# A change to a kernel

A Trainium2 kernel in raw Bass. Each change is traced through the code before it is run; then its result is given, and at the end why.

## The inputs

From the reference program:

~~~python
D_MODEL = 1024
BATCH = 1
SEQ = 512
DEPTH = 1
GRID_W = 64
CTX_LEN = 256
HEAD_DIM = 64
BRANCH_W = 256
N_BRANCH = 4
A_HQ = 4
A_HKV = 2
C_HQ = 4
C_HKV = 2
WINDOW = 128
Q_BLOCK = 128
F_GROUPS = 4
F_GROUP_W = 64
G_HEADS = 4
G_DK = 64
G_DV = 64
G_CHUNK = 32
N_EXPERTS = 16
N_GROUPS = 4
EXPERTS_PER_GROUP = N_EXPERTS // N_GROUPS
TOP_K = 2
D_EXPERT = 256
ROPE_THETA = 10000.0
EPS = 1e-6
MOD_CHUNKS = 6
IN_WIDTHS = (
    A_HQ * HEAD_DIM, A_HKV * HEAD_DIM, A_HKV * HEAD_DIM,
    F_GROUPS * F_GROUP_W,
    C_HQ * HEAD_DIM, C_HKV * HEAD_DIM, C_HKV * HEAD_DIM,
    G_HEADS * G_DK, G_HEADS * G_DK, G_HEADS * G_DK,
    G_HEADS * G_DV, G_HEADS * G_DV,
    N_BRANCH * D_MODEL,
)
IN_SPLITS = tuple(int(v) for v in np.cumsum(IN_WIDTHS)[:-1])
IN_COLS = int(sum(IN_WIDTHS))
kernel_name = 'hybrid_gated_branch_dit_trunk'
_drawn_inputs = setup_inputs
def setup_inputs(seed: int = 0) -> dict:
    key = jax.random.key(seed)
    ks = jax.random.split(key, 24)
    f32 = jnp.float32
    def nrm(k, shape, fan_in, gain=1.0):
        return jax.random.normal(k, shape, f32) * (gain * fan_in ** -0.5)
    def gain_vec(k, shape):
        return 1.0 + 0.05 * jax.random.normal(k, shape, f32)
    return {
        'x': jax.random.normal(ks[0], (BATCH, SEQ, D_MODEL), f32),
        'c': jax.random.normal(ks[1], (BATCH, D_MODEL), f32),
        'ctx': jax.random.normal(ks[2], (BATCH, CTX_LEN, D_MODEL), f32),
        'c_ctx': jax.random.normal(ks[3], (D_MODEL,), f32),
        'mod_w': nrm(ks[4], (DEPTH, D_MODEL, MOD_CHUNKS * D_MODEL), D_MODEL, 0.5),
        'mod_b': 0.01 * jax.random.normal(ks[5], (DEPTH, MOD_CHUNKS * D_MODEL), f32),
        'norm1_g': gain_vec(ks[6], (DEPTH, D_MODEL)),
        'norm2_g': gain_vec(ks[7], (DEPTH, D_MODEL)),
        'w_in': nrm(ks[8], (DEPTH, D_MODEL, IN_COLS), D_MODEL),
        'qnorm_a': gain_vec(ks[9], (DEPTH, HEAD_DIM)),
        'knorm_a': gain_vec(ks[10], (DEPTH, HEAD_DIM)),
        'qnorm_c': gain_vec(ks[11], (DEPTH, HEAD_DIM)),
        'knorm_c': gain_vec(ks[12], (DEPTH, HEAD_DIM)),
        'sink_c': 0.5 * jax.random.normal(ks[13], (DEPTH, C_HQ), f32),
        'hgrn_lb_logits': 0.5 * jax.random.normal(ks[14], (2, DEPTH, G_HEADS * G_DK), f32),
        'hgrn_onorm_g': gain_vec(ks[15], (DEPTH, G_DV)),
        'w_branch': nrm(ks[16], (DEPTH, N_BRANCH, BRANCH_W, D_MODEL), BRANCH_W),
        'w_out': nrm(ks[17], (DEPTH, D_MODEL, D_MODEL), D_MODEL),
        'router_w': nrm(ks[18], (D_MODEL, N_EXPERTS), D_MODEL),
        'router_b': 0.01 * jax.random.normal(ks[19], (N_EXPERTS,), f32),
        'moe_w1': nrm(ks[20], (DEPTH, N_EXPERTS, D_MODEL, D_EXPERT), D_MODEL),
        'moe_w3': nrm(ks[21], (DEPTH, N_EXPERTS, D_MODEL, D_EXPERT), D_MODEL),
        'moe_w2': nrm(ks[22], (DEPTH, N_EXPERTS, D_EXPERT, D_MODEL), D_EXPERT),
    }
def setup_inputs(seed=0):
    import zlib
    import numpy as np
    out = dict(_drawn_inputs(seed))
    spreads = {}
    factors = {'ctx': 3.568,
     'qnorm_a': 7.944,
     'knorm_a': 8.0,
     'qnorm_c': 7.936,
     'knorm_c': 7.038,
     'sink_c': 8.0,
     'hgrn_onorm_g': 4.815}
    for name, (base, spread) in spreads.items():
        noise = np.random.default_rng([zlib.crc32(name.encode()), seed]).standard_normal(out[name].shape)
        drawn = base * np.exp(spread * noise) if base else spread * noise
        out[name] = jnp.asarray(drawn.astype(out[name].dtype))
    for name, factor in factors.items():
        out[name] = (out[name] * factor).astype(out[name].dtype)
    return out
~~~

## The kernel

This version passes the check below. Parts that the changes do not touch are left out, as marked.

~~~python
from contextlib import ExitStack
import numpy as np
import concourse.bass as bass
from concourse import mybir
ALU = mybir.AluOpType
ACT = mybir.ActivationFunctionType
AX = mybir.AxisListType
F32 = mybir.dt.float32
P = 128
D = 1024
KD = D // P
SEQ, CTX = 512, 256
# ... lines 13 to 19 left out
NE, NG = 16, 4
FE = 256
GATE0 = 2560
EPS = 1e-6
SCALE = HD ** -0.5
NEG = -1e30
CW = 512
RING = 3
GRID_W = 64
TABLE = ["ident", "tri_fw", "tri_bw", "rem_fw", "rem_bw", "win_prev", "win_next", "before", "ones", "iota"]
IND = len(TABLE) * P
LOW = IND + NCH
DFT = LOW + 16
TOK = DFT + 256
EOFF = TOK + 2 * XT
# ... lines 35 to 42 stand in the diff
def proj_groups():
    out = []
    for n, load in enumerate(LOADS):
        if load[0] != "in":
            continue
        c = load[1]
        if c == 1:
            out += [(n, c, "feat", ft) for ft in range(2)] + [(n, c, "tok", t) for t in range(XT)]
        else:
            out += [(n, c, "tok", t) for t in [4, 5, 0, 1, 2, 3]]
    return out
def gate_steps():
    return [(b, half, j, LOADS.index(("gate", b, half))) for b in GATE_ORDER for half in range(2) for j in range(4)]
def gate_bank(g):
# ... lines 57 to 65 left out
def build(nc, A, out):
    ctx = ExitStack()
    with ctx:
        def sb(name, shape):
            return ctx.enter_context(nc.sbuf_tensor(name, shape, F32))
        def sem(name):
            return ctx.enter_context(nc.semaphore(name))
# ... lines 73 to 77 left out
        cond = sb("cond", [P, KD, 2])
# ... lines 79 to 90 left out
        gate = sb("gate", [P, XT, NE])
# ... lines 92 to 97 left out
        arena = sb("arena", [P, 49152])
        def region(at, *shape):
            n = int(np.prod(shape))
            v = arena[:, at:at + n]
            if len(shape) == 1:
                return v
            names = "abcd"[:len(shape)]
            return v.rearrange(f"p ({' '.join(names)}) -> p {' '.join(names)}", **dict(zip(names, shape)))
        SLOT = (KD + 2) * CW
        R_RING, R_HT, R_HC, R1 = 0, 15360, 19456, 21504
        R_YT, R_QK, R_V, R_G = 27648, 31744, 36352, 37888
        ring = region(R_RING, RING, KD + 2, CW)
        hT = region(R_HT, KD, SEQ)
        hcT = region(R_HC, KD, CTX)
        xin = region(R1, NT, D)
        yT = region(R_YT, NB, 2, SEQ)
        fuT = yT[:, 1]
        qk = region(R_QK, NT, 12, HD)
        v = region(R_V, NT, BW)
        gf = region(R_G, NT, 512)
        kout = gf
        gv = region(R_G + 3072, NT, BW)
        qinT = region(R_G + 4608, XT, 4, P)
        H = region(R_G + 6656, 4, 18, HD)
        kinT = [region(R_RING + (1 + t // 2) * SLOT + KD * CW + (t % 2) * 4 * P, 4, P) for t in range(XT)]
        gq = region(R_YT, XT, BW)
        gg = region(R_YT + 2048, XT, BW)
        yG = gg
        hf, hlog, hrem, hcum, hncum = (region(R1 + a * 512, 512) for a in range(5))
        hk = region(R1 + 2560, 2, 512)
        egate = region(R1 + 3584, XT, BW)
        lb, omlb = region(R1 + 4608, 512), region(R1 + 5120, 512)
        Vexp = region(R1, 2, 4, NCH, HD)
        attT = region(R1 + 2048, 2, 2, 2, P)
# ... lines 132 to 138 stand in the diff
        kT = region(R_G + 2048, 2, SEQ + CTX)
        Pr = region(R1, 2, 768)
        PT = region(R1 + 1536, 2, 768)
        dftL = region(R1, 2, XT, SEQ)
        gcs = region(R1 + 4096, XT, 512)
        merged = region(R_G + 6656, KD, SEQ)
        th = region(R_HC, 2, SEQ)
        gtmp = region(R_HC + 1024, 2, SEQ)
        m2bc = region(R1, D)
        mcast = region(R1 + 1024, KD, P)
        junk = region(R1 + 4096, D)
        m5bc = region(R1 + 5120, D)
        xr = region(R_QK, XT, D)
        xn2 = region(R_YT, XT, D)
        h2T = hT
        hg = region(R_HT, 2, D)
        hgT = region(R_HT + 2048, KD, P)
        PICKS = 4
        pick = region(R_HT + 3072, PICKS * XT * P // 2).bitcast(mybir.dt.bfloat16).rearrange("p (a t n) -> p a t n", a=PICKS, t=XT)
        ys = region(R_YT, 2, D)
        sl = region(R_YT + 2048, 2 * P)
        aT = region(R_YT + 2304, 2, P)
        a_tok = region(R_YT + 2560, 2 * P)
        yg = [region(a, 2, D) for a in (R_G + 6656, R_G + 6656 + 2 * D, R_HT, R1)]
        WE = KD * FE
        at1 = [R_G, 0, SLOT, 2 * SLOT]
        w13 = [region(a, 2, KD, FE) for a in at1]
        w2 = [[region(a, D), region(b, D)] for a, b in
              ((R_G + 2 * WE, R_G + 2 * WE + D), (R1 + 2048, R1 + 3072), (2 * WE, SLOT + 2 * WE), (2 * SLOT + 2 * WE, R_V))]
        rt = region(R_HC, 2048)
        masks = region(R_HC + 1280, P).bitcast(mybir.dt.bfloat16).rearrange("p (a n) -> p a n", a=2)
        selb = region(R_HC + 1408, XT * NE // 2).bitcast(mybir.dt.bfloat16)
        ps = ctx.enter_context(nc.psum_tensor("ps", [P, 8, 512], F32))
        def const(name):
            i = TABLE.index(name) * P
            return tab[:, i:i + P]
        ident = const("ident")
        rows_in, table_in, small_in = sem("rows_in"), sem("table_in"), sem("small_in")
        x_in = [sem(f"x_in{t}") for t in range(NT)]
        ring_in = [sem(f"ring_in{i}") for i in range(RING)]
# ... lines 179 to 184 stand in the diff
        a1_ready, ssq_done, xn_done = sem("a1_ready"), sem("ssq_done"), sem("xn_done")
        xT_done, cT_done, hT_x, hT_c = sem("xT_done"), sem("cT_done"), sem("hT_x"), sem("hT_c")
        pj_mm, pj_done, qk_zero = sem("pj_mm"), sem("pj_done"), sem("qk_zero")
        lb_zero, lb_exp, dve_step, act_step, pool_step = sem("lb_zero"), sem("lb_exp"), sem("dve_step"), sem("act_step"), sem("pool_step")
        f_ready, log_ready, cum_done, ex_ready, kq_ready = sem("f_ready"), sem("log_ready"), sem("cum_done"), sem("ex_ready"), sem("kq_ready")
        qkinT_done, qinT_ready, kinT_ready, hgrn1_done = sem("qkinT_done"), sem("qinT_ready"), sem("kinT_ready"), sem("hgrn1_done")
        vexp_ready, kv_done, state_step = sem("vexp_ready"), sem("kv_done"), sem("state_step")
        att_done, attm_ready, o_done, o_read, yG_ready = sem("att_done"), sem("attm_ready"), sem("o_done"), sem("o_read"), sem("yG_ready")
        fgc_done, gcs_ready, yF_done, yF_ready = sem("fgc_done"), sem("gcs_ready"), sem("yF_done"), sem("yF_ready")
        qk_norm, rope_done = sem("qk_norm"), sem("rope_done")
        qkT_mm, qkT_ready = sem("qkT_mm"), sem("qkT_ready")
        sc_done, neg_ready, p_ready, ps_ready, pt_mm, pt_act, pt_dve, pv_done, y_copied = (
            sem("sc_done"), sem("neg_ready"), sem("p_ready"), sem("ps_ready"), sem("pt_mm"), sem("pt_act"), sem("pt_dve"),
            sem("pv_done"), sem("y_copied"))
        yT_mm, yT_ready = sem("yT_mm"), sem("yT_ready")
        silu_q = sem("silu_q")
        gate_mm, th_ready, gm_ready, merged_add = sem("gate_mm"), sem("th_ready"), sem("gm_ready"), sem("merged_add")
        mod_ready, mcast_ready, mbc_mm, mbc_ready = sem("mod_ready"), sem("mcast_ready"), sem("mbc_mm"), sem("mbc_ready")
        wo_mm, wo_add, ssq2, xn2_done, x2T_mm, h2T_act, h2T_dve, masks_ready = (
            sem("wo_mm"), sem("wo_add"), sem("ssq2"), sem("xn2_done"), sem("x2T_mm"), sem("h2T_act"), sem("h2T_dve"), sem("masks_ready"))
        rt_mm, rt_exp, gate_ready = sem("rt_mm"), sem("rt_exp"), sem("gate_ready")
        xs_done, pos_mm, route_ready, slot_step = sem("xs_done"), sem("pos_mm"), sem("route_ready"), sem("slot_step")
        pick_ready, pick_mm, tok_ready, tok_step = sem("pick_ready"), sem("pick_mm"), sem("tok_ready"), sem("tok_step")
        hg_in = [sem(f"hg_in{i}") for i in range(2)]
        ys_out = [sem(f"ys_out{i}") for i in range(2)]
        yg_in = [[sem(f"yg_in{t}_{c}") for c in range(2)] for t in range(XT)]
        hg_mm, hgT_act, hgT_dve = sem("hg_mm"), sem("hgT_act"), sem("hgT_dve")
        a_mm, aT_ready, tokb_ready = sem("a_mm"), sem("aT_ready"), sem("tokb_ready")
        h_mm, silu_ready, a_done, y_mm, ys_done = sem("h_mm"), sem("silu_ready"), sem("a_done"), sem("y_mm"), sem("ys_done")
        shift_done = sem("shift_done")
        add_done, gather_go = sem("add_done"), sem("gather_go")
        root_ask, root_done = sem("root_ask"), sem("root_done")
        groups = proj_groups()
        units = attention_units()
        NU = len(units)
        order1 = [4, 5, 0, 1, 2, 3]
        fw_tiles, bw_tiles = [4, 5, 0, 1, 2, 3], [5, 4, 3, 2, 1, 0]
        def last_group(chunk):
            return max(g for g, x in enumerate(groups) if x[1] == chunk) + 1
        def ring_value(n):
            return sum((48 if LOADS[m][1] in (0, 2) else 32) if LOADS[m][0] == "gate" else 16 for m in range(n % RING, n + 1, RING))
        def used_value(n):
# ... lines 227 to 235 stand in the diff
            with eng.If(n > 0):
                with eng.Fori(1, n + 1) as r:
                    body(r)
        def over_experts(eng, body):
            body(0, 0)
            with eng.Fori(0, NE // 4 - 1) as i:
                for o in range(1, 5):
                    body(i, o)
            for o in range(1, 4):
                body(NE // 4 - 1, o)
        def is_last(i, o):
            return isinstance(i, int) and 4 * i + o == NE - 1
        def nth(r, i, o, period=1):
# ... lines 249 to 253 left out
        def _(sp):
            mw = A["mod_w"][0].rearrange("(k p) c -> p k c", p=P)
            wi = A["w_in"][0].rearrange("(k p) c -> p k c", p=P)
            wo = A["w_out"][0].rearrange("(k p) c -> p k c", p=P)
            def load(n):
                if n >= RING:
                    sp.wait_ge(ring_used[n % RING], used_value(n - RING))
                what, c = LOADS[n][0], LOADS[n][1]
                dst, ready = ring[:, n % RING, 0:KD, :], ring_in[n % RING]
                if what == "gate":
                    half = LOADS[n][2]
                    at = GATE0 + c * D + half * CW
                    sp.dma_start(dst, wi[:, :, at:at + CW]).then_inc(ready, 16)
                    wbr = A["w_branch"][0, c][:, half * CW:(half + 1) * CW]
                    if c in (0, 2):
                        for a in range(2):
                            sp.dma_start(ring[a * HD:(a + 1) * HD, n % RING, KD:KD + 2, :],
                                         wbr[a * 2 * HD:(a + 1) * 2 * HD, :].rearrange("(j p) n -> p j n", j=2)).then_inc(ready, 16)
                    else:
                        sp.dma_start(ring[:, n % RING, KD:KD + 2, :], wbr.rearrange("(k p) n -> p k n", p=P)).then_inc(ready, 16)
                else:
                    src = {"mod": mw, "in": wi, "out": wo}[what]
                    sp.dma_start(dst, src[:, :, c * CW:(c + 1) * CW]).then_inc(ready, 16)
# ... lines 277 to 284 left out
            for n in range(3):
                load(n)
# ... lines 287 to 289 left out
            for t in range(NT):
                sp.dma_start(xin[:, t], xs[t] if t < XT else cs[t - XT]).then_inc(x_in[t], 16)
                if t == 1:
                    load(3)
            sp.dma_start(rope[:, :, :, :], A["rope"].rearrange("(t p) f -> p t f", p=P)
                         .rearrange("p t (a f) -> p t a f", a=2)).then_inc(small_in, 16)
            for i, name in enumerate(["qnorm_a", "knorm_a", "qnorm_c", "knorm_c"]):
                sp.dma_start(gain4[:, i], A[name].partition_broadcast(P).rearrange("q a d -> q (a d)")).then_inc(small_in, 16)
            sp.dma_start(onorm[:, :], A["hgrn_onorm_g"].partition_broadcast(P).rearrange("q a d -> q (a d)")).then_inc(small_in, 16)
            sp.dma_start(sink[:, :], A["sink_c"].partition_broadcast(P).rearrange("q a d -> q (a d)")).then_inc(small_in, 16)
            sp.dma_start(rbias[:, :], A["router_b"].partition_broadcast(P)).then_inc(small_in, 16)
            sp.dma_start(rw[:, :, :], A["router_w"].rearrange("(k p) e -> p k e", p=P)).then_inc(small_in, 16)
            for n in range(4, 6):
                load(n)
            sp.wait_ge(xT_done, KD)
            sp.wait_ge(cT_done, KD)
            sp.dma_start(lb, A["hgrn_lb_logits"].partition_broadcast(P).rearrange("q a b d -> q (a b d)")).then_inc(small_in, 16)
            second_gate = LOADS.index(("gate", 3, 1))
            for n in range(6, second_gate):
                load(n)
            sp.wait_ge(yG_ready, XT)
# ... lines 311 to 320 stand in the diff
                sp.dma_start(w13[q][:, 1], A["moe_w3"][0, e].rearrange("e (k p) f -> p (e k) f", p=P)).then_inc(moe_in[q], 16)
                for f in range(2):
                    sp.dma_start(w2[q][f], A["moe_w2"][0, e, f * P:(f + 1) * P].rearrange("e p d -> p (e d)")).then_inc(moe_in[q], 16)
            sp.wait_ge(y_copied, NU)
            load(N_OUT)
            load_expert(0, 0)
            load(N_OUT + 1)
            sp.wait_ge(ring_used[(N_OUT - 1) % RING], used_value(N_OUT - 1))
            load_expert(1, 1)
            xds = xd.rearrange("(t p) d -> t p d", p=P)
            for t in range(XT):
                if t == XT - 1:
                    for n in range(N_OUT, N_LOADS):
                        sp.wait_ge(ring_used[n % RING], used_value(n))
# ... lines 335 to 357 left out
        def _(pe):
# ... lines 359 to 364 left out
            pe.wait_ge(cond_ready, 1)
            for n in range(4):
                pe.wait_ge(ring_in[n % RING], ring_value(n))
                for k in range(KD):
                    last = mm(ps[0:2, 4 + n, :], cond[:, k, :], ring[:, n % RING, k, :], k == 0, k == KD - 1)
                last.then_inc(mrow_mm, 1)
                pe.wait_ge(mrow_mm, n + 1)
                nc.tensor.sem_inc(ring_used[n % RING], 1)
# ... lines 373 to 377 left out
            def mod_sum(m):
                pe.wait_ge(macc_ready, m + 1)
                for j in range(4):
                    last = mm(ps[:, 5, 4 * m + j:4 * m + j + 1], mod_acc(m)[:, j * P:(j + 1) * P], const("ones")[:, 0:1], True, True)
                last.then_inc(macc_mm, 1)
# ... lines 383 to 395 left out
            def proj(g):
                n, c, kind, t = groups[g]
                slot = n % RING
                pe.wait_ge(ring_in[slot], ring_value(n))
# ... lines 400 to 403 left out
                for k in range(KD):
                    w = ring[:, slot, k, :]
# ... lines 406 to 412 left out
                if g + 1 == len(groups) or groups[g + 1][0] != n:
                    pe.wait_ge(pj_mm, g + 1)
                    nc.tensor.sem_inc(ring_used[slot], 1)
# ... lines 416 to 467 left out
            def chunk_out(t):
# ... lines 469 to 473 left out
                for h in range(4):
# ... lines 475 to 480 left out
                    for d in range(2):
                        for j in range(NCH):
                            slot = 4 * t + j + 1 if d == 0 else 16 - (4 * t + j)
                            last = mm(ps[j * CH:(j + 1) * CH, bank, at:at + HD],
                                      qinT[r:r + HD, t, 2 * d + pair, j * CH:(j + 1) * CH],
                                      H[r:r + HD, 2 * d + pair, slot, :], False, d == 1)
                last.then_inc(o_done, 1)
            def gate_rows(g, first, end):
                b, half, j, n = gates[g]
                bank, flight = gate_bank(g)
                at = j * P
                if first == 0:
                    pe.wait_ge(ring_in[n % RING], ring_value(n))
                    if g >= flight:
                        pe.wait_ge(th_ready, g - flight + 1)
                for k in range(first, end):
                    last = mm(ps[:, bank, :], ring[:, n % RING, k, at:at + P], hT[:, k, :], k == 0, k == KD - 1)
# ... lines 498 to 501 left out
                for k in range(2):
                    last = mm(ps[:, bank + 1, :], ring[:, n % RING, KD + k, at:at + P], yT[:, b, k, :], k == 0, k == 1)
                last.then_inc(gate_mm, 1)
                if j == 3:
                    pe.wait_ge(gate_mm, g + 1)
                    nc.tensor.sem_inc(ring_used[n % RING], 1)
            def gate(g):
                gate_rows(g, 0, KD)
            def turn_y(ft, bank):
                for t in range(XT):
                    last = turn(ps[:, bank, t * P:(t + 1) * P], yG[:, t, ft * P:(ft + 1) * P])
                last.then_inc(yT_mm, 1)
            pe.wait_ge(hT_x, KD)
            pe.wait_ge(hT_c, KD)
# ... lines 516 to 529 stand in the diff
            chunk_att(0)
            for t in range(XT):
                if t < 3:
                    proj(24 + 2 * t)
                    proj(25 + 2 * t)
# ... lines 535 to 542 stand in the diff
            for j in range(2):
                turn_y(j, 2 + 2 * j)
            pe.wait_ge(yT_ready, 2)
            gate_rows(0, 4, KD)
            for g in range(1, 4):
                gate(g)
            for t in range(XT):
                if t >= 2:
                    pe.wait_ge(gcs_ready, t - 1)
                for ft in range(2):
                    last = mm(ps[:, 2 + 2 * (t % 2), ft * 256:(ft + 1) * 256], fuT[:, ft, t * P:(t + 1) * P],
                              tab[:, DFT:DFT + 256], True, True)
                last.then_inc(fgc_done, 1)
            pe.wait_ge(gcs_ready, XT)
            pe.wait_ge(dft_in, 16)
            for ft in range(2):
                for s in range(XT):
                    for c in range(2):
                        last = mm(ps[:, 2 + 2 * ft, :], gcs[:, s, ft * 256 + c * P:ft * 256 + (c + 1) * P],
                                  dftL[:, c, s, :], s == 0 and c == 0, s == XT - 1 and c == 1)
# ... lines 563 to 570 stand in the diff
            pairs = [0, 2, 6, 8, 4, 10]
            for j in range(7):
                if j >= 2:
                    pe.wait_ge(qkT_ready, j - 1)
                for t in range(XT):
                    if j < 6:
                        src = qk[:, t, pairs[j]:pairs[j] + 2, :]
                    else:
                        src = qk[:, XT + t % 2, pairs[4 + t // 2]:pairs[4 + t // 2] + 2, :]
                    last = turn(ps[:, 2 + j % 2, t * P:(t + 1) * P], src.rearrange("p h e -> p (h e)"))
                last.then_inc(qkT_mm, 1)
            def scores(u):
                br, j, t = units[u]
                tiles, _ = unit_keys(br, t)
# ... lines 585 to 611 left out
            def probs_v(u):
# ... lines 613 to 619 left out
                for i, kt in enumerate(tiles):
                    for a in range(2):
                        last = mm(ps[a * HD:(a + 1) * HD, 4, 0:P], v[:, kt, at + a * HD:at + (a + 1) * HD],
                                  PT[:, a, i * P:(i + 1) * P], i == 0, i == len(tiles) - 1)
                last.then_inc(pv_done, 1)
            pe.wait_ge(qkT_ready, 7)
            pe.wait_ge(th_ready, 7)
            pe.wait_ge(gm_ready, 7)
            scores(0)
            gate(7)
            for u in range(NU):
                turn_probs(u)
                gate_rows(8 + u, 0, 2)
                if u + 1 < NU:
                    scores(u + 1)
                probs_v(u)
# ... lines 636 to 641 stand in the diff
                    pe.wait_ge(mcast_ready, (g - 26) // 2 + 1)
                    for k in range(KD):
                        last = mm(ps[:, 4 + k // 4, (k % 4) * P:(k % 4 + 1) * P], mcast[:, k, :], ident, True, True)
                    last.then_inc(mbc_mm, 1)
                gate(g)
            def w_out(t):
                for half in range(2):
                    n, m = N_OUT + half, 2 * t + half
                    pe.wait_ge(ring_in[n % RING], ring_value(n))
                    if m >= 2:
                        pe.wait_ge(wo_add, m - 1)
                    for k in range(KD):
                        if m == 0:
                            pe.wait_ge(merged_add, 17 + k)
                        last = mm(ps[:, 2 + m % 2, :], merged[:, k, t * P:(t + 1) * P], ring[:, n % RING, k, :], k == 0, k == KD - 1)
# ... lines 657 to 679 left out
            for n in range(N_OUT, N_LOADS):
                nc.tensor.sem_inc(ring_used[n % RING], 1)
# ... lines 682 to 694 left out
            def experts(r):
# ... lines 696 to 713 left out
                def outputs(i, o):
                    pe.wait_ge(aT_ready, nth(r, i, o))
                    pe.wait_ge(ys_done, nth(r, i, o))
                    for half in range(2):
                        for f in range(2):
                            last = mm(ps[:, 4 + 2 * (o % 2) + half, :], aT[:, f, :], w2[o % 4][f][:, half * 512:(half + 1) * 512],
# ... lines 720 to 749 left out
        def _(act):
# ... lines 751 to 829 left out
            for i, t in enumerate(order1):
# ... lines 831 to 892 left out
            for u, (br, j, t) in enumerate(units):
# ... lines 894 to 948 left out
        def _(dve):
            V = nc.vector
            steps = [0]
            def link(ins):
                steps[0] += 1
                ins.then_inc(dve_step, 1)
                dve.wait_ge(dve_step, steps[0])
# ... lines 956 to 966 left out
            V.tensor_tensor(cond[:, :, :].rearrange("p k s -> p s k"), econd[:, :].rearrange("p (s k) -> p s k", s=2),
                            cols[:, 0:16].rearrange("p (s k) -> p s k", s=2), ALU.mult).then_inc(cond_ready, 1)
# ... lines 969 to 974 left out
            link(V.tensor_tensor(modc[:, 0:16, :], ps[:, 1, 0:32].rearrange("p (c s) -> p c s", s=2),
                                 cols[:, 16:32].unsqueeze(2).broadcast_to([P, 16, 2]), ALU.add))
            V.scalar_tensor_tensor(A1[:, :, :], modc[:, 8:16, :], 1.0, cols[:, 64:72].unsqueeze(2).broadcast_to([P, KD, 2]),
# ... lines 978 to 984 left out
            for a, b, i in ((0, 4, 0), (4, 6, 1), (6, 10, 2), (10, 12, 3)):
                V.tensor_copy(gain12[:, a:b, :], gain4[:, i:i + 1, :].broadcast_to([P, b - a, HD]))
# ... lines 987 to 994 left out
            for i, t in enumerate(order1):
# ... lines 996 to 1012 left out
            V.sem_inc(silu_q, 1)
            for i, t in enumerate(order1):
# ... lines 1015 to 1018 left out
                if t < XT:
                    V.tensor_tensor(hcum.rearrange("p (d n) -> p d n", d=2), hcum.rearrange("p (d n) -> p d n", d=2),
                                    gq[:, t:t + 1, :].broadcast_to([P, 2, BW]), ALU.mult)
# ... lines 1022 to 1031 left out
            for pos in range(NT):
                dve.wait_ge(kv_done, 2 * pos + 2)
                for c in range(NCH):
                    i = pos * NCH + c
                    if i == NT * NCH - 1:
                        break
                    for d in range(2):
                        t = (fw_tiles, bw_tiles)[d][pos]
                        j = c if d == 0 else NCH - 1 - c
                        for pair in range(2):
                            if n >= 4:
                                dve.wait_ge(state_step, n - 3)
                            V.scalar_tensor_tensor(H[:, 2 * d + pair, state_slot(i + 1), :],
                                                   H[:, 2 * d + pair, state_slot(i), :],
                                                   edec[:, t, 2 * d + pair, j:j + 1],
# ... lines 1047 to 1065 stand in the diff
                for par in range(2):
                    for d in range(2):
# ... lines 1068 to 1075 stand in the diff
                dve.wait_ge(o_read, t + 1)
                link(V.tensor_tensor(osq, osb, osb, ALU.mult))
                link(V.tensor_reduce(stat[:, 24:28], osq, AX.X, ALU.add))
                rsqrt(stat[:, 24:28], stat[:, 24:28], 1.0 / HD)
                link(V.tensor_tensor(osb, osb, stat[:, 24:28].unsqueeze(2).broadcast_to([P, 4, HD]), ALU.mult))
                link(V.tensor_tensor(osb, osb, onorm[:, :].unsqueeze(1).broadcast_to([P, 4, HD]), ALU.mult))
                V.tensor_tensor(yG[:, t], osb.rearrange("p a e -> p (a e)"), gg[:, t], ALU.mult).then_inc(yG_ready, 1)
            def gated(g):
                b, half, j, n = gates[g]
                dve.wait_ge(th_ready, g + 1)
                if g >= 10:
                    dve.wait_ge(merged_add, g - 9)
                V.scalar_tensor_tensor(merged[:, half * 4 + j, :] if g < 8 else gtmp[:, g % 2, :], th[:, g % 2, :], 1.0,
                                       ps[:, gate_bank(g)[0] + 1, :], ALU.add, ALU.mult).then_inc(gm_ready, 1)
            dve.wait_ge(yG_ready, XT)
            for t in range(7):
                if t < NT:
                    X = qk[:, t]
                    sq = nsq.rearrange("p (h e) -> p h e", e=HD)
                    link(V.tensor_tensor(sq, X, X, ALU.mult))
                    link(V.tensor_reduce(stat[:, 40:52], sq, AX.X, ALU.add))
                    rsqrt(stat[:, 40:52], stat[:, 40:52], 1.0 / HD)
# ... lines 1098 to 1105 stand in the diff
                for a in range(2):
                    dve.wait_ge(pt_mm, 2 * u + a + 1)
                    if u >= 1:
                        dve.wait_ge(pv_done, u)
                    if w > 512:
                        V.tensor_copy(PT[:, a, 512:w], ps[:, 2 * a + 1, 0:w - 512]).then_inc(pt_dve, 1)
                    else:
                        V.sem_inc(pt_dve, 1)
            def softmax(u):
                br, j, t = units[u]
                tiles, lo = unit_keys(br, t)
                w = len(tiles) * P
                dve.wait_ge(sc_done, u + 1)
                for a in range(2):
# ... lines 1120 to 1122 left out
                    for i, kt in enumerate(tiles[2:] if br else []):
# ... lines 1124 to 1128 left out
                        link(V.tensor_scalar(stat[:, b3:b3 + 1], stat[:, b3:b3 + 1], SCALE, sink[:, h:h + 1], ALU.mult, ALU.max))
                        V.tensor_scalar(stat[:, b3:b3 + 1], stat[:, b3:b3 + 1], -1.0, None, ALU.mult).then_inc(neg_ready, 1)
                    else:
                        V.tensor_scalar(stat[:, b3:b3 + 1], stat[:, b3:b3 + 1], -SCALE, None, ALU.mult).then_inc(neg_ready, 1)
                for a in range(2):
                    b3 = 8 + 4 * ((2 * u + a) % 4)
                    dve.wait_ge(p_ready, 2 * u + a + 1)
                    if br:
                        link(V.tensor_tensor(stat[:, b3 + 1:b3 + 2], stat[:, b3 + 1:b3 + 2], stat[:, b3 + 2:b3 + 3], ALU.add))
                    link(V.reciprocal(stat[:, b3 + 3:b3 + 4], stat[:, b3 + 1:b3 + 2]))
                    V.tensor_scalar(Pr[:, a, 0:w], Pr[:, a, 0:w], stat[:, b3 + 3:b3 + 4], None, ALU.mult).then_inc(ps_ready, 1)
            softmax(0)
            gated(7)
            for u in range(NU):
# ... lines 1143 to 1148 stand in the diff
            link(V.scalar_tensor_tensor(A2[:, :], modc[:, 32:40, 0], 1.0, cols[:, 72:80], ALU.add, ALU.mult))
            dve.wait_ge(y_copied, NU)
            V.tensor_scalar(mcast, modc[:, 16:24, 0:1].broadcast_to([P, KD, P]), 0.5, None, ALU.mult).then_inc(mcast_ready, 1)
            for g in range(24, 32):
                if g == 27:
                    dve.wait_ge(mbc_mm, 1)
                    dve.wait_ge(mbc_ready, 1)
                    V.tensor_copy(mcast, modc[:, 40:48, 0:1].broadcast_to([P, KD, P])).then_inc(mcast_ready, 1)
                gated(g)
            dve.wait_ge(xr_in, 16)
            def residual(m):
                t, half = m // 2, m % 2
                dve.wait_ge(wo_mm, m + 1)
                cut = slice(half * 512, (half + 1) * 512)
                if m >= 2:
                    dve.wait_ge(wo_add, m - 1)
                link(V.tensor_tensor(gtmp[:, m % 2, :], ps[:, 2 + m % 2, :], m2bc[:, cut], ALU.mult))
                V.tensor_tensor(xr[:, t, cut], xr[:, t, cut], gtmp[:, m % 2, :], ALU.add).then_inc(wo_add, 1)
# ... lines 1167 to 1181 left out
            def rank(o, x, n, work):
                g, eqm = (rt[:, work + a * 256:work + a * 256 + n * 16].rearrange("p (n e j) -> p n e j", e=4, j=4) for a in range(2))
                xj = x.unsqueeze(2).broadcast_to([P, n, 4, 4])
                xe = x.unsqueeze(3).broadcast_to([P, n, 4, 4])
                low = tab[:, LOW:LOW + 16].rearrange("p (e j) -> p e j", e=4).unsqueeze(1).broadcast_to([P, n, 4, 4])
# ... lines 1187 to 1196 left out
            link(V.tensor_tensor(bi.rearrange("p (t e) -> p t e", t=XT), sc.rearrange("p (t e) -> p t e", t=XT),
                                 rbias[:, :].unsqueeze(1).broadcast_to([P, XT, NE]), ALU.add))
# ... lines 1199 to 1204 left out
            best = gr.unsqueeze(2).broadcast_to([P, 16, 4])
# ... lines 1206 to 1210 left out
            link(V.tensor_tensor(gate[:, :, :], sc.rearrange("p (t e) -> p t e", t=XT),
                                 rt[:, 228:232].unsqueeze(2).broadcast_to([P, XT, NE]), ALU.mult))
            tE = lambda a: a.rearrange("p (t e) -> p t e", t=XT)
            over_e = lambda a: a.unsqueeze(2).broadcast_to([P, XT, NE])
# ... lines 1215 to 1221 left out
            def token_places():
                eoff = tab[:, EOFF:EOFF + NE].unsqueeze(1).broadcast_to([P, XT, NE])
# ... lines 1224 to 1227 left out
                for to, val in ((place, tE(before)), (base, eoff), (wt, gate[:, :, :])):
# ... lines 1229 to 1239 left out
            V.sem_inc(ys_done, 2)
            V.sem_inc(ys_out[0], 16)
            V.sem_inc(ys_out[1], 16)
            tok_sum = rt[:, 600:604]
            V.tensor_copy(tokb[:, :], tab[:, TOK:TOK + 2 * XT]).then_inc(tokb_ready, 1)
            def experts(r):
# ... lines 1246 to 1252 left out
                def make_picks(first, count):
                    for e in range(first, first + count):
                        if e >= PICKS or not isinstance(r, int):
                            dve.wait_ge(pick_mm, NE * r + (e + 1 - PICKS))
                        V.tensor_tensor(pick[:, e % PICKS], const("iota").unsqueeze(1).broadcast_to([P, XT, P]),
                                        tE(posm)[:, :, e:e + 1].broadcast_to([P, XT, P]), ALU.is_equal).then_inc(pick_ready, 1)
# ... lines 1259 to 1317 left out
        def _(pool):
            G = nc.gpsimd
            steps = [0]
            def link(ins):
                steps[0] += 1
                ins.then_inc(pool_step, 1)
                pool.wait_ge(pool_step, steps[0])
            roots = [0]
            def root(o):
                roots[0] += 1
                pool.wait_ge(root_ask, roots[0])
                G.tensor_tensor(o, o, mhalf[:, 0:o.shape[1]], ALU.pow).then_inc(root_done, 1)
            link(G.memset(mhalf[:, :], -0.5))
            link(G.memset(qk[:, XT:NT, 0:4, :], 0.0))
# ... lines 1332 to 1353 stand in the diff
            pool.wait_ge(pj_done, last_group(4))
            for s in range(2 * NT):
                t = (fw_tiles, bw_tiles)[s % 2][s // 2]
                if s >= 2:
                    pool.wait_ge(kv_done, s - 1)
                G.tensor_tensor(Vexp[:, s % 2], gv[:, t].rearrange("p (h e) -> p h e", h=4).unsqueeze(2).broadcast_to([P, 4, NCH, HD]),
                                tab[:, IND:IND + NCH].unsqueeze(1).unsqueeze(3).broadcast_to([P, 4, NCH, HD]),
                                ALU.mult).then_inc(vexp_ready, 1)
            for t in range(XT):
                root(stat[:, 24:28])
            pool.wait_ge(small_in, 160)
            for t in range(NT):
                root(stat[:, 40:52])
# ... lines 1367 to 1370 left out
                co = rope[:, t, 0:1, :].broadcast_to([P, 12, 32])
                si = rope[:, t, 1:2, :].broadcast_to([P, 12, 32])
                G.tensor_tensor(rtmp[:, 0], x1, co, ALU.mult)
                G.tensor_tensor(rtmp[:, 1], x2, si, ALU.mult)
                G.tensor_tensor(rtmp[:, 2], x1, si, ALU.mult)
                link(G.tensor_tensor(rtmp[:, 3], x2, co, ALU.mult))
                G.tensor_tensor(x1, rtmp[:, 0], rtmp[:, 1], ALU.subtract)
                last = G.tensor_tensor(x2, rtmp[:, 2], rtmp[:, 3], ALU.add)
                last.then_inc(rope_done, 1)
                pool.wait_ge(rope_done, t + 1)
            for g in range(8, 32):
                b, half, j, n = gates[g]
                ft = half * 4 + j
                pool.wait_ge(gm_ready, g + 1)
                G.tensor_tensor(merged[:, ft, :], merged[:, ft, :], gtmp[:, g % 2, :], ALU.add).then_inc(merged_add, 1)
# ... lines 1386 to 1388 left out
            G.tensor_copy(masks[:, 0], const("before"))
            G.tensor_copy(masks[:, 1], const("ones")).then_inc(masks_ready, 1)
            pool.wait_ge(xs_done, 16 * XT)
            def experts(r):
                for e in range(NE):
# ... lines 1394 to 1396 left out
                    G.sem_inc(gather_go, 1)
                    G.indirect_dma_start(hg[:, e % 2], None, xd, bass.IndirectOffsetOnAxis(ap=tok_of[:, e:e + 1], axis=0))\
# ... lines 1399 to 1405 left out
                G.sem_inc(gather_go, 1)
                for t in range(XT):
                    for c in range(2):
                        G.indirect_dma_start(yg[t][:, c], None, ye, bass.IndirectOffsetOnAxis(ap=slot_of[:, t, c:c + 1], axis=0))\
# ... lines 1410 to 1415 left out
def shape_tables():
    s, t = np.meshgrid(np.arange(P), np.arange(P), indexing="ij")
    same = s // CH == t // CH
# ... lines 1419 to 1426 left out
    for i, name in enumerate(TABLE):
# ... lines 1428 to 1435 left out
    for g in range(2):
        r = slice(g * HD, (g + 1) * HD)
# ... lines 1438 to 1463 left out
~~~

## The check

Each version is built for the chip and then run in the instruction-level simulator with its race detector on. The run must end, and the outputs must be finite and agree with the reference within bounds. A version can fail by a data race, a semaphore race, a deadlock, NaN or inf, wrong values, a read of memory that it has not written, or a refusal by the build. The simulator fills memory that was never written with NaN and refuses most reads of bytes that still belong to an earlier tile.

## Change 1, to the kernel above

~~~diff
--- before.py
+++ after.py
@@ -35,8 +35,8 @@
 TABW = EOFF + NE
 CAP = P
 LOADS = ([("mod", c) for c in range(4)]
-         + [("in", 3), ("mod", 4), ("in", 2), ("mod", 5), ("in", 4), ("mod", 6), ("in", 0), ("mod", 7), ("in", 1)]
-         + [("mod", 8), ("mod", 9), ("gate", 3, 0), ("mod", 10), ("mod", 11), ("gate", 3, 1), ("gate", 1, 0), ("gate", 1, 1)]
+         + [("in", 3), ("in", 2), ("in", 4), ("in", 0), ("in", 1)]
+         + [("gate", 3, 0), ("gate", 3, 1), ("gate", 1, 0), ("gate", 1, 1)]
          + [("gate", 0, 0), ("gate", 0, 1), ("gate", 2, 0), ("gate", 2, 1), ("out", 0), ("out", 1)])
 N_LOADS = len(LOADS)
 GATE_ORDER = [3, 1, 0, 2]
@@ -132,7 +132,8 @@
         osb = region(R1 + 3072, 4, HD)
         osq = region(R1 + 3328, 4, HD)
         mrow = region(R_YT, 4, CW)
-        macc = region(R_YT + 3072, 2, CW)
+        modw = region(R_QK, KD, CW)
+        macc = region(R1 + 3072, 2, CW)
         nsq = region(R_G + 3584, 768)
         rtmp = region(R_G + 4352, 4, 12, 32)
         qT = region(R_G, 4, SEQ)
@@ -179,6 +180,7 @@
         ring_used = [sem(f"ring_used{i}") for i in range(RING)]
         mrow_mm, mrow_ready, mrowT = sem("mrow_mm"), sem("mrow_ready"), sem("mrowT")
         macc_ready, macc_mm = sem("macc_ready"), sem("macc_mm")
+        mod_in, mod_used = [sem("mod_in0"), sem("mod_in1")], sem("mod_used")
         dft_in, wb_in, xr_in, out_done = sem("dft_in"), sem("wb_in"), sem("xr_in"), sem("out_done")
         moe_in = [sem(f"moe_in{q}") for q in range(4)]
         rowsT, cols_ready, econd_ready, cond_ready = sem("rowsT"), sem("cols_ready"), sem("econd_ready"), sem("cond_ready")
@@ -227,9 +229,9 @@
             return n // RING + 1
         gates = gate_steps()
         N_OUT = LOADS.index(("out", 0))
-        mods_late = [n for n, x in enumerate(LOADS) if x[0] == "mod"][4:]
+        MODS = 8
         def mod_acc(m):
-            return (macc if m < 3 else gtmp)[:, m % 2, :]
+            return macc[:, m % 2, :]
         def extra_rounds(eng, body):
             eng.wait_ge(route_ready, 1)
             n = eng.value_load(extra[0:1, 0:1], min_val=0, max_val=3)
@@ -311,10 +313,20 @@
             sp.dma_start(dftL, A["dft_long"].rearrange("c (s p) t -> p c s t", p=P)).then_inc(dft_in, 16)
             load(second_gate)
             load(second_gate + 1)
+            load(second_gate + 2)
             sp.wait_ge(qkT_ready, 7)
+            def load_mod(m, half):
+                if m:
+                    sp.wait_ge(mod_used, 2 * (m - 1) + half + 1)
+                k = slice(4 * half, 4 * half + 4)
+                sp.dma_start(modw[:, k, :], mw[:, k, (4 + m) * CW:(5 + m) * CW]).then_inc(mod_in[half], 16)
+            for m in range(MODS):
+                for half in range(2):
+                    load_mod(m, half)
+                if m % 2 == 0:
+                    load(second_gate + 3 + m // 2)
+            sp.wait_ge(mod_used, 2 * MODS)
             sp.dma_start(xr, A["x"][0].rearrange("(t p) d -> p t d", p=P)).then_inc(xr_in, 16)
-            for n in range(second_gate + 2, N_OUT):
-                load(n)
             def load_expert(q, e):
                 e = bass.ds(e, 1)
                 sp.dma_start(w13[q][:, 0], A["moe_w1"][0, e].rearrange("e (k p) f -> p (e k) f", p=P)).then_inc(moe_in[q], 16)
@@ -516,14 +528,10 @@
             pe.wait_ge(table_in, 16)
             for g in range(12):
                 proj(g)
-                if g == 9:
-                    mod_sum(0)
             for i in range(NT):
                 log_sums(i)
                 proj(12 + i)
                 turn_qk_in(i)
-                if i in (0, 4):
-                    mod_sum(1 + i // 4)
             for pos in range(NT):
                 proj(18 + pos)
                 chunk_kv(pos)
@@ -535,8 +543,6 @@
                 chunk_out(t)
                 if t + 1 < XT:
                     chunk_att(t + 1)
-                if t < 3:
-                    mod_sum(3 + t)
             pe.wait_ge(pj_done, len(groups))
             gate_rows(0, 0, 4)
             pe.wait_ge(yG_ready, XT)
@@ -563,8 +569,6 @@
                 last.then_inc(yF_done, 1)
             for g in range(4, 7):
                 gate(g)
-                if g >= 5:
-                    mod_sum(g + 1)
             pe.wait_ge(rope_done, XT)
             pe.wait_ge(qk_norm, NT)
             pe.wait_ge(yF_ready, 2)
@@ -636,6 +640,9 @@
                 if u == 8:
                     pe.wait_ge(y_copied, 8)
                 gate_rows(8 + u, 2, KD)
+                if u >= 2 and u % 2 == 0:
+                    mod_sum(u // 2 - 1)
+            mod_sum(MODS - 1)
             pe.wait_ge(y_copied, NU)
             for g in range(24, 32):
                 if g in (26, 28):
@@ -1047,19 +1054,25 @@
                                                    ps[:, 3 + d, pair * 256 + j * HD:pair * 256 + (j + 1) * HD],
                                                    ALU.mult, ALU.add).then_inc(state_step, 1)
                             n += 1
-            def mod_partial(m):
-                n = mods_late[m]
-                slot, acc = n % RING, mod_acc(m)
-                dve.wait_ge(ring_in[slot], ring_value(n))
-                dve.wait_ge(macc_mm, m - 1)
-                link(V.tensor_scalar(acc, ring[:, slot, 0, :], cond[:, 0, 0:1], None, ALU.mult))
-                for k in range(1, KD):
-                    last = V.scalar_tensor_tensor(acc, ring[:, slot, k, :], cond[:, k, 0:1], acc, ALU.mult, ALU.add)
-                    if k < KD - 1:
+            def mod_partial(m, half):
+                acc = mod_acc(m)
+                dve.wait_ge(mod_in[half], 16 * (m + 1))
+                if half == 0:
+                    if m >= 2:
+                        dve.wait_ge(macc_mm, m - 1)
+                    link(V.tensor_scalar(acc, modw[:, 0, :], cond[:, 0, 0:1], None, ALU.mult))
+                else:
+                    dve.wait_ge(mod_used, 2 * m + 1)
+                for k in range(4 * half + (half == 0), 4 * half + 4):
+                    last = V.scalar_tensor_tensor(acc, modw[:, k, :], cond[:, k, 0:1], acc, ALU.mult, ALU.add)
+                    if k % 4 < 3:
                         link(last)
-                last.then_inc(macc_ready, 1)
-                dve.wait_ge(macc_ready, m + 1)
-                V.sem_inc(ring_used[slot], 1)
+                if half == 0:
+                    last.then_inc(mod_used, 1)
+                else:
+                    last.then_inc(macc_ready, 1)
+                    dve.wait_ge(macc_ready, m + 1)
+                    V.sem_inc(mod_used, 1)
             dve.wait_ge(pj_done, 20)
             for t in range(XT):
                 dve.wait_ge(att_done, t + 1)
@@ -1068,8 +1081,6 @@
                         last = V.tensor_tensor(attT[:, par, d], ps[:, par, d * 256:(d + 1) * 256].rearrange("p (a c) -> p a c", a=2),
                                                const("tri_bw" if d else "tri_fw").unsqueeze(1).broadcast_to([P, 2, P]), ALU.mult)
                 last.then_inc(attm_ready, 1)
-                if t < 3:
-                    mod_partial(3 + t)
                 dve.wait_ge(o_done, t + 1)
                 V.tensor_copy(osb.rearrange("p (a b) e -> p b a e", b=2),
                               ps[:, 2:4, 0:128].rearrange("p b (a e) -> p b a e", a=2)).then_inc(o_read, 1)
@@ -1098,8 +1109,6 @@
                     link(V.tensor_tensor(X, X, stat[:, 40:52].unsqueeze(2).broadcast_to([P, 12, HD]), ALU.mult))
                     V.tensor_tensor(X, X, gain12[:, :, :], ALU.mult).then_inc(qk_norm, 1)
                 gated(t)
-                if t in (2, 4):
-                    mod_partial(5 + t // 2)
             def pt_copy(u):
                 br, j, t = units[u]
                 w = len(unit_keys(br, t)[0]) * P
@@ -1143,6 +1152,7 @@
                 pt_copy(u)
                 if u + 1 < NU:
                     softmax(u + 1)
+                mod_partial(u // 2, u % 2)
                 gated(8 + u)
             dve.wait_ge(macc_mm, 8)
             link(V.tensor_tensor(modc[:, 16:48, 0:1], ps[:, 5, 0:32].unsqueeze(2), cols[:, 32:64].unsqueeze(2), ALU.add))
@@ -1332,22 +1342,6 @@
             G.memset(qk[:, XT:NT, 6:10, :], 0.0).then_inc(qk_zero, 1)
             for t in range(0, NT, 2):
                 root(stat[:, t:t + 2])
-            def mod_partial(m):
-                n = mods_late[m]
-                slot, acc = n % RING, mod_acc(m)
-                pool.wait_ge(cond_ready, 1)
-                pool.wait_ge(ring_in[slot], ring_value(n))
-                if m >= 2:
-                    pool.wait_ge(macc_mm, m - 1)
-                w = ring[:, slot, 0:KD, :]
-                link(G.tensor_tensor(w, w, cond[:, :, 0:1].broadcast_to([P, KD, CW]), ALU.mult))
-                link(G.tensor_tensor(w[:, 0:4], w[:, 0:4], w[:, 4:8], ALU.add))
-                link(G.tensor_tensor(w[:, 0:2], w[:, 0:2], w[:, 2:4], ALU.add))
-                G.tensor_tensor(acc, w[:, 0], w[:, 1], ALU.add).then_inc(macc_ready, 1)
-                pool.wait_ge(macc_ready, m + 1)
-                G.sem_inc(ring_used[slot], 1)
-            for m in range(3):
-                mod_partial(m)
             pool.wait_ge(table_in, 16)
             pool.wait_ge(kq_ready, NT)
             pool.wait_ge(qkinT_done, XT)
~~~

### Trace

1. The hunks, in order.
 - `LOADS`: the eight late `("mod", c)` entries leave the ring list, so every later load index changes, and for most of them the slot `n % RING` too.
 - Regions: new `modw` at `R_QK`, 4096 words; `macc` moves from `R_YT + 3072` to `R1 + 3072`, 1024 words.
 - Semaphores: `mod_in[0..1]` and `mod_used` are new.
 - `mods_late` becomes `MODS = 8`; `mod_acc` always uses `macc`, no longer `gtmp`.
 - SP: one more gate load before `qkT_ready`, then 16 half loads into `modw` mixed with `load(second_gate + 3 + m // 2)`; `xr` moves after `mod_used` 16.
 - PE: the old `mod_sum` calls go; new ones sit in the unit loop and after it (PSUM bank 5).
 - DVE: `mod_partial(m, half)` rewritten, and called once per unit.
 - Pool: its `mod_partial` and its three calls go, with the `cond_ready`, `ring_in` and `macc_mm` waits in them.

2. New load indices: mod 0..3 are n=0..3; in 3,2,4,0,1 are n=4..8; gates (3,0),(3,1),(1,0),(1,1),(0,0),(0,1),(2,0),(2,1) are n=9..16; out is n=17,18. So `second_gate`=10, `N_OUT`=17, `N_LOADS`=19. `used_value(n)` is `n // 3 + 1`. PE adds one per load: mod rows for 0..3, `proj` at a chunk's last group, `gate_rows` at `j == 3`, and the tail for out. Each slot is credited in load order and only by PE, so the counts hold.

3. Does a gate load overwrite `kinT`, which lives in the `KD*CW` tail of slots 1 and 2? Load 9, the only gate load before `yG_ready`, goes to slot 0. Loads 10 and 11 (slots 1 and 2) follow `sp.wait_ge(yG_ready, XT)`. Each `yG` tile comes after `o_done` on DVE, and the attention products precede it on PE. The tails are dead by then.

4. `modw` covers 31744..35840, inside `qk` (31744..36352), and `v` starts at 36352. The first load follows `qkT_ready` 7, so the seven transposes that read `qk` have been made and copied out. Writers of `qk` (rope, norm) finished before those transposes through `rope_done` and `qk_norm`. Who reads `modw`? Only DVE, after `mod_in[half]` reaches `16 * (m + 1)`. Reuse for m=1, half 0 waits `mod_used` 1; half 1 waits 2; m=7, half 1 waits 14. Only one DMA per `mod_in` semaphore is in flight, so neither count can be filled by another transfer.

5. `xr` also starts at `R_QK` and now waits `mod_used` 16, the last increment after DVE passes `macc_ready` 8. All reads of `modw` are then finished.

6. `macc` covers R1+3072..R1+4096. `PT` ends at R1+3072 and `gcs` starts at R1+4096. `osb` and `osq` were DVE scratch, finished before. `dftL` reaches R1+4096, but its PE reads precede scores, and DVE has passed `sc_done` 1 in `softmax(0)` before the first `mod_partial`. The two halves of `macc` are reused at m=2 after `macc_mm` 1, so PE has read m=0 first.

7. Can the new waits form a cycle? DVE calls (0,0) at u=0, (0,1) at u=1, ..., (7,1) at u=15; PE runs `mod_sum(0)` at the end of u=2, `mod_sum(6)` at u=14 and `mod_sum(7)` after the loop. `mod_sum(m)` needs DVE through u=2m+1, while that trip needs `scores(2m+2)`, issued in PE trip 2m+1. On SP, load 13 needs g=7 (before the loop); load 14 needs g=11 (u=3) after `mod_used` 4 (u=3); load 16 needs g=19 (u=11) after `mod_used` 12. Gates 16..19 use load 13, gates 20..23 load 14. Progress continues in each trip.

8. Bank 5: the former `mod_sum` calls left columns there from the twelve projections until DVE's read after the unit loop. The new calls write those 32 columns in that window, each matmul complete in itself with start and stop. DVE reads after `macc_mm` 8. The `mcast` product on banks 4 and 5 follows `mcast_ready`, which DVE signals after that read.

9. The removed Pool block leaves Pool with `table_in` next; its ring writes are gone as well. The `link` counter keeps its own running total. `gtmp` loses a user, which removes a hazard.

10. The slot shift must also be set against code that assumes a slot. Printed SP tail: `load(N_OUT)`, `load_expert(0, 0)`, `load(N_OUT + 1)`, `sp.wait_ge(ring_used[(N_OUT - 1) % RING], used_value(N_OUT - 1))`, `load_expert(1, 1)`. The expert regions are fixed: `at1 = [R_G, 0, SLOT, 2 * SLOT]`, so `w13[1]` is arena words 0..4096. Since `R_RING`=0 and SLOT=5120, that is the `0:KD` part of ring slot 0.

11. Which load owns slot 0 there? Before the change, the list had 27 entries: `N_OUT`=25 (slot 1), 26 (slot 2), and N_OUT-1=24 (slot 0). Waiting for load 24 freed exactly the slot that `w13[1]` covers, and the out weights sat in slots 1 and 2. After it, load 17 goes to slot 2, load 18 to slot 0, and the wait watches load 16 in slot 1. So slot 0 holds `("out", 1)` when `load_expert(1, 1)` writes it.

12. Does anything else delay that expert load? Load 18 waits for load 15, released at g=27. The wait on slot 1 is met at `used_value(16)`=6, when g=31 ends on PE, before `w_out`. `load_expert` has only DMA calls and no wait, as the diff and the printed continuation show. The `for n in range(N_OUT, N_LOADS)` wait comes later, at t=XT-1. Meanwhile `w_out(t)` reads `ring[:, n % RING, k, :]` with n=18, slot 0, for t=0..3, guarded only by `ring_in`. The two DMAs also write the same bytes: load 18's completion is never awaited by SP, and the Trainium skill's DMA page says that two DMAs through one engine or queue are not ordered.

13. Forecast: slot 0 takes the second half of `w_out` and expert 1's `w13` with no semaphore between the writes, nor between the expert write and PE's reads. This happens on every schedule and the race detector should name it. Wrong values would follow from the same overlap, but the race is met first. The `modw`, `macc` and bank 5 accesses close.

Verdict before the run: it fails with a data race (chance of passing: 4 in 100).

### Result

The version failed with a data race.

~~~text
RaceCondition: Single-core race (core 0)
WRITE(arena) without proper synchronization with prior op WRITE(arena) that updates ring_in0 to 176, but this WRITE only waited on ring_in0 >= 160. Both are SDMA packets (numbered per (queue, engine) ring, over the whole run, in the order their producers registered them): prior is packets on HWDGE queue of SP (qSPDynamicHW) engines 0,1,2,3,4,5,6,7,8,9,10,11,12,13,14,15 (#75 on engine 0); current is packets on HWDGE queue of SP (qSPDynamicHW) engines 0,1,2,3,4,5,6,7,8,9,10,11,12,13,14,15 (#76 on engine 0): same ring (engine 0), but no packet from #75 up to (not including) #76 carries DMB or WB, [cut]
Prior Instruction I-163 :  SP DMACopy wait:S[ring_used0]>=6 out=[dt.float32@arena_set:[[49152, 128], [512, 8], [1, 512]]] in=[dt.float32@in_w_out_set+512:[[1024, 128], [131072, 8], [1, 512]]] queue=qSPDynamicHW mode=Copy oob_is_err=True cce_op=AluOpType.bypass single_packet=False ant_dge_precooked=True  update:S[ring_in0]+=16
Current Instruction I-165 :  SP DMACopy wait:S[ring_used1]>=6 out=[dt.float32@arena_set:[[49152, 128], [256, 8], [1, 256]]] in=[dt.float32@in_moe_w1_set+262144:[[256, 128], [32768, 8], [1, 256]]] queue=qSPDynamicHW mode=Copy oob_is_err=True cce_op=AluOpType.bypass single_packet=False ant_dge_precooked=True  update:S[moe_in1]+=16
~~~

## Trying a fix

Steps 10 to 12 found this fault. The prior I-163 is `load(18)`, raising `ring_in0` to 176; I-165 writes `w13[1]` after only `ring_used1` 6. The message is cut. A repair must put `w13[1]` in slot 1, which that wait frees, and `w13[2]` in slot 0.

~~~diff
--- before.py
+++ after.py
@@ -163,5 +163,5 @@
         yg = [region(a, 2, D) for a in (R_G + 6656, R_G + 6656 + 2 * D, R_HT, R1)]
         WE = KD * FE
-        at1 = [R_G, 0, SLOT, 2 * SLOT]
+        at1 = [R_G, SLOT, 0, 2 * SLOT]
         w13 = [region(a, 2, KD, FE) for a in at1]
         w2 = [[region(a, D), region(b, D)] for a, b in
~~~

Expert 1 now writes words 5120..9216, whose last load, 16, is released before the write. Load 17 keeps slot 2 and load 18 slot 0 until `w_out` ends. The `w2` regions lie in the slot tails or outside the ring, so no new overlap arises. The risk is in left-out lines: experts 2 and 3 likely load only after both out slots are released, and an address could be assumed elsewhere. Wrong late modulation values could also still be hidden. Chance of passing: 90 in 100.

The patched version passed the check.

The run confirms that moving `w13[1]` to slot 1 and `w13[2]` to slot 0 is enough for the check; the patched version was not run on a chip. The patch cures the fault: it adds no wait and gives up no part of the change. Its remark on experts 2 and 3 guesses at left-out lines. The sentence that a repair must move the two regions says too much: holding `load_expert(1, 1)` back until PE has released load 18 would also order this write, at the old address. The order in `at1` is still a literal, so another shift of the `out` loads by a count that is not a multiple of `RING` would need it, or the wait, checked again.

## Why change 1 failed

A fixed region laid over a ring slot may be written only after the latest load issued to those same bytes has landed and its readers have finished, and a later load to those bytes must wait until the region's own use is over. Here that latest load was load 18, and the wait named load 16, in another slot. Before the change, `N_OUT - 1` and `w13[1]` both fell on slot 0, by the length of `LOADS` alone.

A chip would likely be harmed too (not run): the Trainium skill says DMAs through the same queue are not ordered, and `w_out(t)` reads slot 0 on `ring_in` alone, so expert weights could replace `w_out`.

The trace in hindsight. The forecast was right, and steps 10 to 12 decided it. Step 8 rests partly on left-out lines, `gate_bank` and the body of `scores`, for other users of bank 5. The patched version keeps `modw`, `macc` and the new `mod_sum` schedule, which settles those doubts for the simulator. Step 12's other pair, the expert write against PE's reads of slot 0, was not reported; the patch removes it as well.

To carry over. When a change alters the length or the order of a list whose index modulo the ring size picks a buffer slot, recompute the slot of each later load, and compare it with every fixed address laid over that ring and with the slot that the guarding wait frees.
